# A change to a kernel

A Trainium2 kernel in raw Bass. Each change is traced through the code before it is run; then its result is given, and at the end why.

## The inputs

From the reference program:

~~~python
D_MODEL = 1024
BATCH = 1
SEQ = 256
DEPTH = 2
DH = 64
QBLK = 128
NSA_HEADS = 8
NSA_GROUPS = 2
NSA_R = NSA_HEADS // NSA_GROUPS
L_CMP = 32
D_CMP = 16
CMP_HIDDEN = 128
L_SLC = 64
N_SEL = 8
WINDOW = 512
MLA_HEADS = 4
MLA_NOPE = 64
MLA_ROPE = 32
MLA_V = 64
MLA_Q_LORA = 384
MLA_KV_LORA = 128
ROPE_THETA = 10000.0
FOX_HEADS = 4
XA_HEADS = 4
MEM_LEN = 256
D_FF = 4 * D_MODEL
T5_BUCKETS = 32
T5_MAX_DIST = 128
NSA_W = NSA_HEADS * DH
NSA_KV = NSA_GROUPS * DH
MLA_W = MLA_HEADS * MLA_V
FOX_W = FOX_HEADS * DH
XA_W = XA_HEADS * DH
IN_SIZES = (NSA_W, NSA_KV, NSA_KV, NSA_KV, NSA_KV, NSA_KV, NSA_KV, 3 * NSA_HEADS,
            MLA_Q_LORA, MLA_KV_LORA, MLA_ROPE,
            FOX_W, FOX_W, FOX_W, FOX_HEADS)
N_IN = sum(IN_SIZES)
DN_ALPHA = (2 * DEPTH) ** 0.25
DN_BETA = (8 * DEPTH) ** -0.25
LN_EPS = 1e-5
RMS_EPS = 1e-6
NEG = -1e30
FORCE = 1e4
BRANCH_W = D_MODEL // 2
N_BRANCHES = 3
POOL_WINDOWS = (2, 4, 8, 16)
POOL_GROUPS = 4
RET_HEADS = 4
RET_CHUNK = 128
def setup_inputs(seed=0):
    out = dict(first_inputs(seed))
    for name, value in second_inputs(seed + 1).items():
        if name != "x":
            out[name + "_2"] = value
    return out
def setup_inputs(seed=0):
    import zlib
    import numpy as np
    out = dict(_drawn_inputs(seed))
    spreads = {}
    factors = {'cmp_pe': 6.588,
     'mla_q_norm': 8.0,
     'mla_kv_norm': 8.0,
     'b_ada_2': 4.66,
     'pool_scale_2': 3.999,
     'ret_norm_g_2': 6.827,
     'rwkv_w2_2': 7.319,
     'rwkv_a0_2': 7.826,
     'rwkv_k_k_2': 3.738,
     'rwkv_k_a_2': 3.877,
     'rwkv_ln_w_2': 7.105,
     'rwkv_ln_b_2': 43.423}
    for name, (base, spread) in spreads.items():
        noise = np.random.default_rng([zlib.crc32(name.encode()), seed]).standard_normal(out[name].shape)
        drawn = base * np.exp(spread * noise) if base else spread * noise
        out[name] = __import__('jax').numpy.asarray(drawn.astype(out[name].dtype))
    for name, factor in factors.items():
        out[name] = (out[name] * factor).astype(out[name].dtype)
    return out
~~~

## The kernel

This version passes the check below. Parts that the changes do not touch are left out, as marked.

~~~python
import collections
from contextlib import ExitStack
import numpy as np
import concourse.bass as bass
from concourse import mybir
F32 = mybir.dt.float32
I32 = mybir.dt.int32
F32R = mybir.dt.float32r
ALU = mybir.AluOpType
ACT = mybir.ActivationFunctionType
AX = mybir.AxisListType.X
L = 2
NEG = -1e30
ALPHA = float(4 ** 0.25)
PW = 2048
RAW, SPLIT = 3, 2
EH = float(np.exp(-0.5))
def offsets(items):
    table, at = {}, 0
# ... lines 20 to 62 left out
PLAN = [(l, key, NARROW.get(key, PW)) for part in (FIRST, SECOND) for l in range(L) for key in part.split()]
PIECE = {(l, key): n for n, (l, key, width) in enumerate(PLAN)}
# ... lines 65 to 69 left out
    l, key, width = PLAN[n]
    if key in WINDOWED:
        return key in POOL_LOW
    return key[0] in "hbo" and key != "h0_0" or key == "rw0" or (key, l) == ("rw6", 1)
def ahead(n):
    l, key, width = PLAN[n]
    if key in ("misc", "fq", "fk", "fv", "xq", "xo", "dn3_3") or key[0:2] in ("rw", "rq", "rk", "rv", "rg", "pg", "wg") \
# ... lines 77 to 88 left out
    def now(self):
        return self.sem, self.n
    def mark(self, *name):
        self.table[name if len(name) > 1 else name[0]] = (self.sem, self.n)
# ... lines 93 to 102 left out
    def wait_ge(self, sem, n):
        if self.met.get(id(sem), 0) < n:
            self.met[id(sem)] = n
            self.e.wait_ge(sem, n)
# ... lines 107 to 118 left out
    def take(self, w, *name, keep=False):
        b = self.order.pop(0)
        for sem, n in self.freed.get(self.held[b], {}).values():
            w.wait_ge(sem, n)
        self.held[b] = name
        self.where[name] = b
        if not keep:
            self.order.append(b)
        return self.tiles[b]
    def give(self, *name):
        self.order.append(self.where[name])
    def __getitem__(self, name):
        return self.tiles[self.where.get(name, 0)]
    def free(self, name, at):
        self.freed.setdefault(name, {})[id(at[0])] = at
def v(ap, **k):
    names = list(k)
    return ap.rearrange("p (" + " ".join(names) + ") -> p " + " ".join(names), **{a: b for a, b in k.items() if b})
def f32(a):
    return a.bitcast(F32)
class Mem:
    def __init__(self, nc, ctx):
# ... lines 141 to 144 left out
            return [v(stack.enter_context(nc.sbuf_tensor(name + h, [128, n], F32R))[:, :], **dims) for h in "hl"]
        self.ring = ctx.enter_context(nc.sbuf_tensor("ring", [128, RAW, PW], F32))
        self.parts = [[ctx.enter_context(nc.sbuf_tensor(f"part{i}{h}", [128, PW], F32R))[:, :] for h in "hl"]
                      for i in range(SPLIT)]
        self.X = pair(ctx, "X", k=8, n=256)
        self.cg = cg = sb(ctx, "cg", CGN)
        G = lambda n: cg[:, CGO[n][0]:CGO[n][1]]
        self.ident, self.blk, self.ui, self.negh, self.one, self.valid = (
            G(n) for n in ("ident", "blk", "ui", "negh", "one", "valid"))
        self.hsel = v(G("hsel"), c=4, h=8)
        x = sb(ctx, "x", 2048)
        self.x3 = v(x, t=2, c=1024)
        self.small = sb(ctx, "small", 160)
        self.adac = sb(ctx, "adac", 48)
        self.ci = sb(ctx, "ci", 16)
# ... lines 160 to 164 left out
        self.cst = v(sb(ctx, "cst", 36 * L), l=L, c=36)
        s1 = ExitStack()
        S = lambda n, c: sb(s1, n, c)
        self.hid = hid = S("hid", 6144)
        self.xTr = v(hid[:, 4096:6144], k=8, n=256)
        self.toep = v(hid[:, 2048:4096], h=8, k=256)
# ... lines 171 to 173 left out
        self.bias = v(S("bias", 2048), h=8, k=256)
# ... lines 175 to 180 left out
        self.mg = v(rows, k=8, n=256)
# ... lines 182 to 198 left out
        self.A1 = pair(s1, "A", k=8, n=256)
        self.raws = [S("raw0", 512), S("raw1", 512)]
# ... lines 201 to 208 left out
        self.Pr = [S(f"Pr{i}", 512) for i in range(3)]
# ... lines 210 to 218 left out
        self.xk = v(self.K4.rearrange("p t h d -> p (t h d)")[:, 0:512], c=2, n=256)
        s1.close()
        s2 = ctx.enter_context(ExitStack())
        S = lambda n, c: sb(s2, n, c)
        self.c2 = c2 = S("c2", C2O["dm"][0])
# ... lines 224 to 226 left out
        self.v2b = S("v2b", 1024)
        self.grow = S("grow", 1024)
# ... lines 229 to 258 left out
class Zone:
    def __init__(self, Z):
        z = lambda a, n: Z[:, a * 512:(a + n) * 512]
        self.rq3, self.rv3, self.rk3, self.u3 = (v(z(2 * i, 2), t=2, c=512) for i in range(4))
        self.xs = v(z(10, 4), t=2, c=1024)
        self.turn = [z(14, 1), z(15, 1)]
        self.ee = v(z(10, 2), c=4, n=256)
        self.praw = z(12, 2)[:, 0:514].rearrange("p (c n) -> p c n", c=2)
        self.wa = z(14, 1)[:, 0:256]
        self.n8 = z(15, 1)[0:8, 0:256]
        self.qTr = v(z(8, 2), h=4, n=256)
# ... lines 270 to 297 left out
    return u[2] == (3 if u[0][0] == "n" else 1)
STAT = {"n0": 0, "n1": 1, "m": 2, "x": 2, "f": 3}
# ... lines 300 to 305 stand in the diff
    return out
def jobs2():
    names = [f"{n}{j}" for n in ("rq", "rk", "u", "rv", "rg", "pg", "wg") for j in range(2)]
    names += [f"h{b}_{j}" for b in range(3) for j in range(4)] + ["pr"]
    return [[n] for n in names + [f"bw{b}_{hf}" for b in range(2) for hf in range(2)]]
PROJ_T = {"fq": "fq", "fk": "fk", "q0": "nq0", "q1": "nq1", "ks": "kskw"}
PROJ_N = {"misc": "misc", "fv": "fv", "cq0": "cq0", "cq1": "cq1", "vs": "vsvw"}
# ... lines 313 to 326 left out
class Engines:
    def __init__(self, nc, ctx, A, out):
        sem = lambda n: ctx.enter_context(nc.semaphore(n))
        self.A, self.out = A, out
        self.mem = Mem(nc, ctx)
        self.psum = Psum([ctx.enter_context(nc.psum_tensor(f"ps{i}", [128, 512], F32)) for i in range(8)])
# ... lines 333 to 339 stand in the diff
        self.restart()
    def restart(self):
        self.psum.restart()
        self.tensor = Signal(self.sems["tensor"], self.done)
# ... lines 344 to 346 left out
    def raw(self, n):
# ... lines 348 to 350 left out
def tensor_program(w, K):
    e, M, P, ps, at, done = w.e, K.mem, K.tensor, K.psum, K.at, K.done
    ident, ui, X = M.ident, M.ui, M.X
    def mm(o, a, b, st, sp):
        return e.matmul(o, a, b, start=st, stop=sp)
    def mm3(o, a, b, st, sp):
        mm(o, a[0], b[0], st, False)
        mm(o, a[0], b[1], False, False)
        return mm(o, a[1], b[0], False, sp)
    def turn(o, a):
        return e.transpose(o, a, ident[0:a.shape[0], 0:a.shape[0]])
    def weights(l, key):
        n = PIECE[l, key]
        if key.startswith(PLAIN):
            w.wait_ge(*at["piece", n])
            return K.raw(n)
        w.wait_ge(*at["low", n, 0])
        w.wait_ge(*at["low", n, 1])
        return K.part(n)
    def gemmT(l, name, key, xT, x_at, widths=(128, 128), nk=8, k0=0, ncol=256, col0=0, frees=True):
        n = PIECE[l, key]
        hl = [v(h[:, 0:nk * ncol], k=nk, c=ncol) for h in weights(l, key)]
# ... lines 373 to 383 left out
    def gemmN(l, name, key, xT, x_at, ncol=256):
        n = PIECE[l, key]
        hl = [v(h, k=8, c=ncol) for h in weights(l, key)]
        t = ps.take(w, name, l)
        for i in range(2):
            for k in range(8):
                w.wait_ge(*at[x_at + (k // 2,)])
                last = mm3(t[:, i * 256:i * 256 + ncol], [h[:, k, i * 128:(i + 1) * 128] for h in xT],
# ... lines 392 to 397 stand in the diff
            for step in x_at[c // 4]:
                w.wait_ge(*at[step])
            for m in range(2):
# ... lines 401 to 413 stand in the diff
        tok = slice(i * 128, (i + 1) * 128)
        if kind[0] == "n":
            r = slice(64 * (h // 4), 64 * (h // 4) + 64)
# ... lines 417 to 446 left out
        nt, S = key_tiles(u), M.Sr[slot(l, u)]
# ... lines 448 to 475 left out
    def job1(l, name):
        if name in PROJ_T:
            gemmT(l, name, PROJ_T[name], X, xkey(l))
        elif name in PROJ_N:
# ... lines 480 to 485 stand in the diff
            w.wait_ge(*at["toep"])
            for i in range(4):
                t = ps.take(w, "bias", i)
                mm(t[:, :], M.hid[:, 520:648], M.toep[:, 2 * i:2 * i + 2, :], True, True).then_inc(*P("bias", i))
# ... lines 490 to 498 left out
        elif name in ("h0", "h1"):
# ... lines 500 to 570 left out
    def turn_out(l, c):
# ... lines 572 to 575 left out
        for m in range(2):
            for i in range(2):
                a, q, _ = srcs[c + m]
                last = turn(t[:, (m * 2 + i) * 128:(m * 2 + i + 1) * 128], a[:, i, q * 128:(q + 1) * 128])
        last.then_inc(*P("OT", c // 2, l))
    def mixer(l):
# ... lines 582 to 603 left out
        for j in range(4):
            gemmT(l, ("br", 0, j), f"br{j // 2}", M.A1, ("OT", l), nk=4, ncol=512, col0=256 * (j % 2), frees=j % 2 == 1)
        for bq in (2, 1):
            for j in range(4):
# ... lines 608 to 618 stand in the diff
        attention(l, "x")
# ... lines 620 to 622 left out
        for m in range(2):
# ... lines 624 to 656 stand in the diff
    for l in range(L):
# ... lines 658 to 705 left out
        for _ in range(4):
# ... lines 707 to 730 left out
        for src, n in ((M.bt, "bN"), (M.kt, "kN")):
# ... lines 732 to 903 left out
    for l in range(L):
# ... lines 905 to 910 left out
        P.mark("end2", l)
        jobs.rest()
        P.mark("PR read", l)
        for j in range(4):
# ... lines 915 to 921 stand in the diff
    X, x3, xh3, small, ui = M.X, M.x3, M.xh3, M.small, M.ui
# ... lines 923 to 925 left out
    def split_to(n):
        while state["split"] <= min(n, len(PLAN) - 1):
            m = state["split"]
            state["split"] += 1
            if m in SPLIT_NO and not low_on_pool(m):
                raw, (hi, lo), c = K.raw(m), K.part(m), PLAN[m][2] // 2
                for h in range(2):
                    w.wait_ge(*at["hi", m, h])
                    e.tensor_tensor(lo[:, h * c:h * c + c], raw[:, h * c:h * c + c], f32(hi[:, h * c:h * c + c]),
                                    ALU.subtract).then_inc(*V("low", m, h))
    def use(l, key):
        split_to(ahead(PIECE[l, key]))
    def bank(*name):
        w.wait_ge(*done[name if len(name) > 1 else name[0]])
        return ps[name]
    def low(raw, hl, *name):
        return e.tensor_tensor(hl[1], raw, f32(hl[0]), ALU.subtract).then_inc(*V(*name))
# ... lines 943 to 964 stand in the diff
        w.wait_ge(*at["rstd", name, l])
        e.scalar_tensor_tensor(out=s[:, 0:1], in0=s[:, 26:27], scalar=-1.0, in1=s[:, 31:32], op0=ALU.mult,
                               op1=ALU.mult).then_inc(*V("shift", name, l))
        for h in range(2):
# ... lines 969 to 971 left out
            else:
                w.wait_ge(*done["T", f"ln{n - 1}", l, 3])
                w.wait_ge(*at["x", f"ln{n - 1}", l])
            e.tensor_scalar(xh3[:, 0, c], x3[:, 0, c], s[:, 24:25], s[:, 30:31], ALU.subtract,
                            ALU.mult).then_inc(*V("xh", 0, h, name, l))
    def norm_turned(l, n):
        name = f"ln{n}"
        lo = V1N * l
        g = M.v1[:, lo + V1O["lng"][0] + 8 * n:lo + V1O["lng"][0] + 8 * n + 8]
        b = M.v1[:, lo + V1O["lnb"][0] + 8 * n:lo + V1O["lnb"][0] + 8 * n + 8]
        after("v1")
        turned(("T", name, l), ("X", name, l), g, b, M.raws)
    def turned(src, dst, g, b, raws):
# ... lines 985 to 1004 stand in the diff
        a, b = M.rt[:, 0, 0:nh], M.rt[:, 1, 0:nh]
        w.wait_ge(*V.now())
        e.tensor_tensor(a, s4, rc[:, i, :].unsqueeze(1).unsqueeze(1).to_broadcast([128, nh, 2, 16]), ALU.mult).then_inc(*V())
        e.tensor_tensor(b, s4, rs[:, i, :].unsqueeze(1).unsqueeze(1).to_broadcast([128, nh, 2, 16]), ALU.mult).then_inc(*V())
# ... lines 1009 to 1031 left out
    def soften(l, u):
# ... lines 1033 to 1037 left out
        S, b = M.Sr[slot(l, u)][:, :, 0:nk], v(t[:, :], j=2, k=256)[:, :, 0:nk]
        scale = float(96 ** -0.5) if u[0] == "m" else 0.125
# ... lines 1040 to 1046 left out
        e.tensor_reduce(column(M.nmv, u), S, AX, ALU.max, negate=True).then_inc(*V("max", u, l))
    def close(l, u):
        kind, i, _ = u
# ... lines 1050 to 1107 left out
    def cmp_proj(l, s_):
# ... lines 1109 to 1118 left out
        for g in range(2):
            src = M.dup[:, s_, g, 0:1]
# ... lines 1121 to 1153 left out
        elif name in PROJ_N:
# ... lines 1155 to 1158 left out
        elif name in ("cmpk", "cmpv"):
            cmp_proj(l, int(name == "cmpv"))
        elif name in ("h0", "h1"):
# ... lines 1162 to 1166 left out
                e.tensor_copy(M.bias[:, 2 * i:2 * i + 2, :], bank("bias", i)[:, :]).then_inc(*V("bias", i))
# ... lines 1168 to 1243 left out
        e.tensor_tensor(v(M.xtmp, h=8, d=64), v(t[:, :], h=8, d=64), ri.unsqueeze(2).to_broadcast([128, 8, 64]),
                        ALU.mult).then_inc(*V())
# ... lines 1246 to 1252 left out
    def mixer(l):
# ... lines 1254 to 1280 left out
        for bq in (0, 2, 1):
            for j in range(4):
# ... lines 1283 to 1293 left out
                else:
                    tmp = M.Pr[k % 2]
# ... lines 1296 to 1299 left out
                    e.tensor_tensor(m, m, tmp, ALU.add).then_inc(*V("merged", bq, j, l))
# ... lines 1301 to 1304 left out
        for j in range(4):
            use(l, f"mix{j}")
            if j == 0:
                w.wait_ge(*at["memhi", l])
                low(M.memT, M.A1, "mem", l, 0)
                for q in range(1, 4):
                    V.mark("mem", l, q)
            if (l, j) == (0, 0):
# ... lines 1313 to 1319 stand in the diff
        use(l, "xv")
        t = bank("xv", l)
# ... lines 1322 to 1325 left out
        attention(l, "x")
        w.wait_ge(*at["xOThi", l])
# ... lines 1328 to 1336 stand in the diff
        small_, cs, tmp = small, M.cs, M.Pr[0]
        after("pos")
# ... lines 1339 to 1360 left out
        w.wait_ge(*V.now())
        e.tensor_scalar(rr, rr, -1.0, float(np.pi / 2), ALU.mult, ALU.add).then_inc(*V("turned angles"))
# ... lines 1363 to 1372 stand in the diff
        e.tensor_scalar(c[:, 16:24], c[:, 16:24], 0.25, None, ALU.mult).then_inc(*V())
        e.tensor_scalar(c[:, 24:28], second_vectors(l, "w0"), 0.5, None, ALU.mult).then_inc(*V())
        e.tensor_scalar(c[:, 28:32], second_vectors(l, "a0"), 0.5, None, ALU.mult).then_inc(*V())
        e.tensor_scalar(c[:, 32:36], second_vectors(l, "ka"), -1.0, 1.0, ALU.mult, ALU.add).then_inc(*V("cst", l))
    def mlp(l):
        for g in range(4):
            for j in range(4 * g, 4 * g + 4):
                use(l, f"up{j}")
                raw = M.raws[j % 2]
                hv = v(raw, c=2, n=256)
# ... lines 1383 to 1412 stand in the diff
            return
        w.wait_ge(*at["rows", 2, l])
        for i, h in ((1, 0), (1, 1), (0, 1)):
            c = slice(512 * h, 512 * h + 512)
            w.wait_ge(*at["xh", i, h, "ln2", l])
            e.tensor_tensor(x3[:, i, c], xh3[:, i, c], M.rows[:, c], ALU.mult).then_inc(*V())
# ... lines 1419 to 1435 left out
    def rms(first):
        if first:
            q4 = v(small[:, 36:40], i=2, h=2)
            w.wait_ge(*at["squares"])
            e.tensor_tensor(sc2[:, 2:4], q4[:, :, 0], q4[:, :, 1], ALU.add).then_inc(*V())
            w.wait_ge(*V.now())
# ... lines 1442 to 1448 stand in the diff
        w.wait_ge(*V.now())
# ... lines 1450 to 1506 left out
    def prepare(l, jobs):
# ... lines 1508 to 1517 left out
        c_ = M.cst[:, l, :]
# ... lines 1519 to 1731 left out
    for l in range(L):
# ... lines 1733 to 1745 left out
            merge(l, 2, hf)
# ... lines 1747 to 1764 stand in the diff
    for i in range(2):
        e.scalar_tensor_tensor(out=x3[:, i, :], in0=x3[:, i, :], scalar=sc2[:, 4 + i:5 + i], in1=M.fgr, op0=ALU.mult,
                               op1=ALU.mult).then_inc(*V("out", i))
def scalar_program(w, K):
    e, M, S, ps, at, done = w.e, K.mem, K.scalar, K.psum, K.at, K.done
    X, x3, xh3, small = M.X, M.x3, M.xh3, M.small
    state = {"split": 0}
    def act(o, a, f, **k):
        return e.activation(o, a, f, **k)
    def copy(o, a):
        return e.activation(o, a, ACT.Copy)
    def split_to(n):
        while state["split"] <= min(n, len(PLAN) - 1):
            m = state["split"]
            state["split"] += 1
            if m in SPLIT_NO:
                raw, hi, c = K.raw(m), K.part(m)[0], PLAN[m][2] // 2
# ... lines 1782 to 1788 left out
    def bank(*name):
        w.wait_ge(*done[name if len(name) > 1 else name[0]])
        return ps[name]
# ... lines 1792 to 1794 left out
    def layernorm(l, n):
# ... lines 1796 to 1799 left out
        else:
            w.wait_ge(*done["T", f"ln{n - 1}", l, 3])
            w.wait_ge(*at["x", f"ln{n - 1}", l])
        for h in range(2):
            c = slice(512 * h, 512 * h + 512)
# ... lines 1805 to 1821 stand in the diff
        b = M.v1[:, lo + V1O["lnb"][0] + 8 * n:lo + V1O["lnb"][0] + 8 * n + 8]
        w.wait_ge(*at["v1"])
        turned(("T", f"ln{n}", l), ("X", f"ln{n}", l), g, b, M.raws)
    def turned_weights(l, u):
        t = bank("pT", u, l)
        old = three_before(l, u)
        if old:
            w.wait_ge(*done["pv", old[0], old[1]])
        c = 2 * key_tiles(u) * 128
        copy(M.Pr[slot(l, u)][:, 0:c], t[:, 0:c]).then_inc(*S("pT", u, l))
# ... lines 1832 to 1854 left out
        act(az, az, ACT.Exp, scale=-1.0).then_inc(*S())
        w.wait_ge(*at["cg"])
        w.wait_ge(*S.now())
        act(az, az, ACT.Ln, bias=M.one).then_inc(*S("softplus", l))
# ... lines 1859 to 1880 left out
        elif name in PROJ_N:
# ... lines 1882 to 1885 left out
        elif name in ("cmpk", "cmpv"):
            use(l, name)
        elif name in ("h0", "h1"):
# ... lines 1889 to 1954 left out
    def cross(l):
# ... lines 1956 to 1963 left out
        copy(M.A1[0][:, 0:2, :], v(bank("xOT", l)[:, :], c=2, n=256)).then_inc(*S("xOThi", l))
# ... lines 1965 to 1967 left out
    def mlp(l):
        for g in range(4):
            for j in range(4 * g, 4 * g + 4):
                use(l, f"up{j}")
# ... lines 1972 to 1978 stand in the diff
                copy(M.A1[0][:, 2 * (j % 4):2 * (j % 4) + 2, :], hv).then_inc(*S("hhi", j, l))
            for j in range(4):
                use(l, f"dn{j}_{g}")
                if (l, g, j) == (0, 1, 0):
                    w.wait_ge(*at["angles"])
                    act(M.cs[:, 1], v(M.Pr[0][:, 0:128], t=2, d=64), ACT.Sin).then_inc(*S())
                    w.wait_ge(*at["turned angles"])
                    act(M.cs[:, 0], v(M.Pr[0][:, 128:256], t=2, d=64), ACT.Sin).then_inc(*S("cs"))
# ... lines 1987 to 2034 left out
    def prepare(l, jobs):
# ... lines 2036 to 2043 left out
        c_ = M.cst[:, l, :]
# ... lines 2045 to 2084 left out
        act(ee, M.cu, ACT.Exp, scale=-1.0).then_inc(*S("e-", l))
# ... lines 2086 to 2090 left out
        for n, dst in (("bN", M.bN), ("kN", M.kN)):
# ... lines 2092 to 2131 left out
def gpsimd_program(w, K):
    e, M, G, ps, at, done, A, here = w.e, K.mem, K.gpsimd, K.psum, K.at, K.done, K.A, K.here
    x3, xh3, small, sc2 = M.x3, M.xh3, M.small, M.sc2
# ... lines 2135 to 2152 left out
    def job1(l, name):
        key = PROJ_T.get(name) or PROJ_N.get(name) or {"h0": "w1k", "h1": "w1v", "up": "uq"}.get(name, name)
        if (l, key) in PIECE:
# ... lines 2156 to 2169 left out
    def mixer(l):
        steps = fills(l)
# ... lines 2172 to 2176 left out
        if l == 0:
# ... lines 2178 to 2181 left out
            src = bass.AP(tensor=row.tensor, offset=row.offset, ap=[[1, 128], [512, 8], [1, 256]])
# ... lines 2183 to 2187 left out
        root(small[:, 36:40], small[:, 36:40], 4).then_inc(*G("crstd", l))
# ... lines 2189 to 2192 left out
            use(l, f"br{b}")
        w.wait_ge(*at["merged", l])
# ... lines 2195 to 2214 stand in the diff
        mixer(l)
        layernorm(l, 0)
        use(l, "xk")
        use(l, "xv")
        norm_rows(l, 0)
        use(l, "xq")
# ... lines 2221 to 2229 stand in the diff
    w.wait_ge(*at["rows", 2, L - 1])
    w.wait_ge(*at["xh", 0, 0, "ln2", L - 1])
    e.tensor_tensor(x3[:, 0, 0:512], xh3[:, 0, 0:512], M.rows[:, 0:512], ALU.mult).then_inc(*G())
    w.wait_ge(*G.now())
    e.tensor_tensor(x3[:, 0, 0:512], x3[:, 0, 0:512], M.rows[:, 1024:1536], ALU.add).then_inc(*G("x", 0, 0, "fast"))
# ... lines 2235 to 2243 left out
        for src, n in ((Z.rq3, "rq"), (Z.rk3, "rk")):
# ... lines 2245 to 2269 left out
    for l in range(L):
# ... lines 2271 to 2282 left out
        for _ in range(5):
            jobs.fill()
        w.wait_ge(*at["bt a", l])
        c_, ka = M.cst[:, l, 32:36], V2N * l + V2O["ka"][0]
# ... lines 2287 to 2326 left out
def sync_program(w, K):
    e, M, at, done, A, here = w.e, K.mem, K.at, K.done, K.A, K.here
    state = {"piece": 0}
    def load_to(n):
        while state["piece"] <= min(n, len(PLAN) - 1):
            m = state["piece"]
            state["piece"] += 1
            if m >= RAW:
                if m - RAW in SPLIT_NO:
                    w.wait_ge(*at["low", m - RAW, 1])
                else:
                    w.wait_ge(*done["piece", m - RAW])
            l, key, width = PLAN[m]
            e.dma_start(K.raw(m), A["w"][PK[l, key], :, 0:width]).then_inc(*here[f"piece{m % RAW}"]("piece", m))
    def load(name, dst, src, *step):
        e.dma_start(dst, src).then_inc(*here[name](*(step or (name,))))
# ... lines 2343 to 2353 left out
    for l in range(L):
        load_to(PIECE[l, "fv"] + 2)
        if l == 0:
            load("x", M.x3, A["x"])
# ... lines 2358 to 2370 stand in the diff
        for n in ("ar a", "e-", "kd", "bt a"):
            w.wait_ge(*at[n, l])
        load("late", M.late, A["c2"][:, C2O["dm"][0]:C2N], "late", l)
    load_to(PIECE[L - 1, "out2"])
    w.wait_ge(*done["end2", L - 1])
# ... lines 2376 to 2383 left out
def build(nc, A, out):
    with ExitStack() as ctx:
        K = Engines(nc, ctx, A, out)
        for program in (tensor_program, vector_program, scalar_program, gpsimd_program, sync_program):
            program(Port(Count()), K)
        K.at, K.done = ({k: a for k, a in t.items() if a[0] is not None} for t in (K.at, K.done))
# ... lines 2390 to 2392 left out
        def _(e):
            tensor_program(Port(e), K)
        @block.vector
        def _(e):
            vector_program(Port(e), K)
        @block.scalar
        def _(e):
            scalar_program(Port(e), K)
        @block.gpsimd
        def _(e):
            gpsimd_program(Port(e), K)
        @block.sync
        def _(e):
            sync_program(Port(e), K)
def constants():
    f = np.float32
    P = 128
    p = np.arange(P)
    cg = np.zeros((P, CGN), f)
    def put(arr, table, name, val):
        arr[:, table[name][0]:table[name][1]] = np.asarray(val, f).reshape(val.shape[0], -1) if hasattr(val, "shape") else val
# ... lines 2414 to 2450 left out
    c2 = np.zeros((P, C2N), f)
# ... lines 2452 to 2472 left out
        M = ((j[:, None] <= i[None, :]) & (j[:, None] > i[None, :] - w)) / np.minimum(i + 1, w)[None, :] \
# ... lines 2474 to 2480 left out
def host_layout(I):
    cg, c1, c2, oh = constants()
# ... lines 2483 to 2487 left out
    def put(l, key, m):
        a = kc(m)
        W[PK[(l, key)], :, 0:a.shape[1]] = a
# ... lines 2491 to 2495 left out
    v2b = np.zeros((L, 128, 1024), f)
    cat = lambda *a: np.concatenate(a, axis=1)
    for l in range(L):
# ... lines 2499 to 2503 left out
        for key, c in (("cmpk", wi[:, nkc]), ("cmpv", wi[:, nvc])):
# ... lines 2505 to 2511 left out
        put(l, "w1k", I["cmp_w1"][l, 0]); put(l, "w1v", I["cmp_w1"][l, 1])
        for b in range(3):
            for j in range(4):
                put(l, f"g{b}_{j}", I["w_gate"][l][:, b * 1024 + j * 256:b * 1024 + (j + 1) * 256])
# ... lines 2516 to 2530 stand in the diff
        for n, key in enumerate(("u", "pg", "rq", "rk", "rv", "rg")):
            for j in range(2):
                put(l, f"{key}{j}", w2[:, r[n] + j * 256:r[n] + (j + 1) * 256])
# ... lines 2534 to 2559 left out
        for n, key in (("w0", "rwkv_w0_2"), ("a0", "rwkv_a0_2"), ("kk", "rwkv_k_k_2"), ("ka", "rwkv_k_a_2"),
                       ("lnw", "rwkv_ln_w_2"), ("lnb", "rwkv_ln_b_2")):
# ... lines 2562 to 2572 left out
def kernel(**inputs):
# ... lines 2574 to 2578 left out
    A = {}
    for k, a in arrays.items():
        A[k] = nc.dram_tensor(f"in_{k}", a.shape, _mybir.dt.from_np(a.dtype), kind="ExternalInput").ap()
# ... lines 2582 to 2586 left out
~~~

## The check

Each version is built for the chip and then run in the instruction-level simulator with its race detector on. The run must end, and the outputs must be finite and agree with the reference within bounds. A version can fail by a data race, a semaphore race, a deadlock, NaN or inf, wrong values, a read of memory that it has not written, or a refusal by the build. The simulator fills memory that was never written with NaN and refuses most reads of bytes that still belong to an earlier tile.

## Change 1, to the kernel above

~~~diff
--- before.py
+++ after.py
@@ -300,6 +300,7 @@
 def fills(l):
     steps = {"f": "cq0|cq1|q0|q1|ks|vs", "n": "cmpk|cmpv|g0_0 h0|latents|g0_1 h1|up|g0_2|kc|g0_3 cs0|turn|g1_0 cT0|cv0 cs1|"
                                               "g1_1|cT1|g1_2 cv1||g1_3|", "m": "g2_0 OT0|OT1|g2_1 OT3||g2_2|g2_3"}
+    steps["x"] = "ada2|ada3|ada4|ada5|ada6|ada7"
     out = {kind: [s.split() for s in text.split("|")] for kind, text in steps.items()}
     if l == 0:
         out["f"][3].append("bias")
@@ -333,7 +334,7 @@
         self.scr = nc.dram_tensor("scr", (8, 512), F32, kind="Internal").ap()
         self.sems = {n: sem(n + "_done") for n in ("tensor", "vector", "scalar", "gpsimd")}
         arrivals = ["xT0", "xT1", "cg", "c", "v2", "pos", "freq", "c1", "v1", "oh", "x", "memT", "late", "fg", "rows",
-                    "c2", "v2b", "scr", "toep", "out0", "out1", "ada0", "ada1"] + [f"piece{i}" for i in range(RAW)]
+                    "c2", "v2b", "scr", "toep", "out0", "out1", "ada0", "ada1", "ada2"] + [f"piece{i}" for i in range(RAW)]
         self.sems |= {n: sem(n + "_here") for n in arrivals}
         self.at = collections.defaultdict(lambda: (None, 0))
         self.done = collections.defaultdict(lambda: (None, 0))
@@ -392,6 +393,34 @@
                            [h[:, k, :] for h in hl], k == 0, k == 7)
         last.then_inc(*P(name, l))
         P.mark("piece", n)
+    def wide(l, name, key, j, xT, x_at, first=True, last=True):
+        ch, kh = j // 2, j % 2
+        hl = [v(h, k=4, c=512) for h in weights(l, key)]
+        for i in range(2):
+            t = ps.take(w, name, i, ch, l, keep=True) if first and kh == 0 else ps[name, i, ch, l]
+            for k in range(4):
+                w.wait_ge(*at[x_at + ((4 * kh + k) // 2,)])
+                m = mm3(t[:, :], [h[:, 4 * kh + k, i * 128:(i + 1) * 128] for h in xT], [h[:, k, :] for h in hl],
+                        first and kh == 0 and k == 0, last and kh == 1 and k == 3)
+            if last and kh == 1:
+                m.then_inc(*P(name, i, ch, l))
+                ps.give(name, i, ch, l)
+        if not (last and kh == 1):
+            m.then_inc(*P())
+        P.mark("piece", PIECE[l, key])
+    def ada(l, j):
+        if j == 0:
+            ps.take(w, "ada", l, keep=True)
+            w.wait_ge(*at["c act"])
+        t, o = ps["ada", l], 2048 * (j % 3)
+        w.wait_ge(*at["ada", l, j])
+        for m in range(2):
+            for k in range(8):
+                c = o + 256 * k + 128 * m
+                last = mm(t[:, 2 * j + m:2 * j + m + 1], M.hid[:, c:c + 128], M.ci[:, k:k + 1], k == 0, k == 7)
+        last.then_inc(*P("ada", l, j))
+        if j == 11:
+            ps.give("ada", l)
     def turn_x(src, name, *x_at):
         for c in range(0, 8, 2):
             t = ps.take(w, *name, c // 2)
@@ -401,13 +430,6 @@
                 for i in range(2):
                     last = turn(t[:, (m * 2 + i) * 128:(m * 2 + i + 1) * 128], src[:, i, (c + m) * 128:(c + m + 1) * 128])
             last.then_inc(*P(*name, c // 2))
-    def ada_column(l, j):
-        t = ps.take(w, "ada", l, j)
-        w.wait_ge(*at["ada sum", l, j])
-        o = 4096 + 256 * (j % 6)
-        for m in range(2):
-            last = mm(t[:, m:m + 1], M.hid[:, o + 128 * m:o + 128 * m + 128], M.one, True, True)
-        last.then_inc(*P("ada", l, j))
     def queries(l, u, j):
         kind, i, p = u
         h = pair_heads(u)[j]
@@ -480,6 +502,8 @@
             gemmN(l, name, PROJ_N[name], X, xkey(l), ncol=64 if name == "misc" else 256)
         elif name in ("cmpk", "cmpv"):
             gemmT(l, name, name, X, xkey(l))
+        elif name[0:3] == "ada":
+            ada(l, int(name[3]))
         elif name[0] == "g":
             gemmT(l, name, name, X, xkey(l))
         elif name == "bias":
@@ -608,11 +632,13 @@
                 gemmT(l, ("br", bq, j), f"br{bq + 1}", M.A1, ("OT", l), nk=2, k0=2 + 2 * bq, ncol=1024, col0=256 * j,
                       frees=j == 3)
         for j in range(4):
-            gemmN(l, ("mix", j), f"mix{j}", X, ("mg", l))
+            wide(l, "mix", f"mix{j}", j, X, ("mg", l))
     def cross(l):
         gemmT(l, "xk", "xk", M.A1, ("mem", l))
         gemmN(l, "xv", "xv", M.A1, ("mem", l))
         turn_x(M.xh3, ("T", "ln0", l), *[[("xh", 0, h, "ln0", l), ("xh", 1, h, "ln0", l)] for h in range(2)])
+        ada(l, 0)
+        ada(l, 1)
         gemmT(l, "xq", "xq", X, ("X", "ln0", l))
         for n in ("xk", "xv", "xq"):
             w.wait_ge(*at[n, l])
@@ -624,33 +650,27 @@
             for i in range(2):
                 last = turn(t[:, (m * 2 + i) * 128:(m * 2 + i + 1) * 128], M.accm[:, i, m * 128:(m + 1) * 128])
         last.then_inc(*P("xOT", l))
+        ada(l, 8)
         hl = [v(h, k=2, c=1024) for h in weights(l, "xo")]
         w.wait_ge(*at["xOT", l])
-        for j in range(4):
-            t = ps.take(w, "xo", j, l)
-            for i in range(2):
+        for i in range(2):
+            for ch in range(2):
+                t = ps.take(w, "xo", i, ch, l)
                 for k in range(2):
-                    last = mm3(t[:, i * 256:(i + 1) * 256], [h[:, k, i * 128:(i + 1) * 128] for h in M.A1],
-                               [h[:, k, j * 256:(j + 1) * 256] for h in hl], k == 0, k == 1)
-            last.then_inc(*P("xo", j, l))
+                    last = mm3(t[:, :], [h[:, k, i * 128:(i + 1) * 128] for h in M.A1],
+                               [h[:, k, ch * 512:(ch + 1) * 512] for h in hl], k == 0, k == 1)
+                last.then_inc(*P("xo", i, ch, l))
         P.mark("piece", PIECE[l, "xo"])
+        ada(l, 9)
     def mlp(l):
         turn_x(M.xh3, ("T", "ln1", l), *[[("xh", 0, h, "ln1", l), ("xh", 1, h, "ln1", l)] for h in range(2)])
+        ada(l, 10)
+        ada(l, 11)
         for g in range(4):
             for j in range(4 * g, 4 * g + 4):
                 gemmT(l, ("up", j), f"up{j}", X, ("X", "ln1", l))
             for j in range(4):
-                hl = [v(h, k=8, c=256) for h in weights(l, f"dn{j}_{g}")]
-                tt = [ps.take(w, "dn", j, g, i, l) for i in range(2)]
-                for k in range(8):
-                    w.wait_ge(*at["h", 4 * g + k // 2, l])
-                    for i in range(2):
-                        last = mm3(tt[i][:, 0:256], [h[:, k, i * 128:(i + 1) * 128] for h in M.A1], [h[:, k, :] for h in hl],
-                                   k == 0, k == 7)
-                last.then_inc(*P("dn", j, g, l))
-                P.mark("piece", PIECE[l, f"dn{j}_{g}"])
-                if 3 <= 4 * g + j < 15:
-                    ada_column(l, 4 * g + j - 3)
+                wide(l, "dn", f"dn{j}_{g}", j, M.A1, ("h", l, g), first=g == 0, last=g == 3)
         if l < L - 1:
             turn_x(M.xh3, ("T", "ln2", l), *[[("xh", 0, h, "ln2", l), ("xh", 1, h, "ln2", l)] for h in range(2)])
     w.wait_ge(*at["cg"])
@@ -915,7 +935,7 @@
             gemmT(l, ("bw", 2, j), f"bw2_{j // 2}", M.A2[l], ("A2", l), nk=4, ncol=512, col0=256 * (j % 2), frees=j % 2 == 1)
         P.mark("A2 read", l)
         for j in range(4):
-            gemmN(l, ("out", j), f"out{j}", X, ("mg2", l))
+            wide(l, "out", f"out{j}", j, X, ("mg2", l))
     P.mark("end")
 def vector_program(w, K):
     e, M, V, ps, at, done = w.e, K.mem, K.vector, K.psum, K.at, K.done
@@ -943,22 +963,20 @@
     def copy_out(l, name, dst, src):
         e.tensor_copy(dst, src).then_inc(*V(name, l))
         ps.free((name, l), V.now())
-    def residual(l, name, j, t, scale, *gone):
-        o = x3[:, :, j * 256:(j + 1) * 256]
-        e.scalar_tensor_tensor(out=o, in0=o, scalar=scale, in1=v(t[:, :], t=2, c=256), op0=ALU.mult,
-                               op1=ALU.add).then_inc(*V())
-        ps.free(name, V.now())
-        for i in range(2):
-            w.wait_ge(*V.now())
-            stats(i, j)
-    def stats(i, j):
-        q = 64 + 24 * i + 6 * j
-        e.bn_stats(small[:, q:q + 6], x3[:, i, j * 256:(j + 1) * 256]).then_inc(*V())
+    def residual(l, name, i, ch):
+        o, t = x3[:, i, ch * 512:(ch + 1) * 512], bank(name, i, ch, l)
+        e.scalar_tensor_tensor(out=o, in0=o, scalar=ALPHA, in1=t[:, :], op0=ALU.mult, op1=ALU.add).then_inc(*V())
+        ps.free((name, i, ch, l), V.now())
+        w.wait_ge(*V.now())
+        stats(i, ch)
+    def stats(i, ch):
+        q = 64 + 24 * i + 6 * ch
+        e.bn_stats(small[:, q:q + 6], x3[:, i, ch * 512:(ch + 1) * 512]).then_inc(*V())
     def layernorm(l, n):
         s, name = small, f"ln{n}"
         w.wait_ge(*V.now())
         for i in range(2):
-            e.bn_aggr(s[:, 24 + 2 * i:26 + 2 * i], s[:, 64 + 24 * i:88 + 24 * i]).then_inc(*V())
+            e.bn_aggr(s[:, 24 + 2 * i:26 + 2 * i], s[:, 64 + 24 * i:76 + 24 * i]).then_inc(*V())
         w.wait_ge(*V.now())
         mv = v(s[:, 24:28], i=2, a=2)
         e.tensor_scalar(s[:, 28:30], mv[:, :, 1], 1e-5, None, ALU.add).then_inc(*V("var", name, l))
@@ -985,20 +1003,16 @@
         for c in range(0, 8, 2):
             raw = v(raws[(c // 2) % 2], c=2, n=256)
             hl = [h[:, c:c + 2, :] for h in X]
-            if c % 4 == 0:
-                t = bank(*src, c // 2)
-                for m in range(2):
-                    e.tensor_scalar(raw[:, m, :], t[:, m * 256:(m + 1) * 256], g[:, c + m:c + m + 1],
-                                    b[:, c + m:c + m + 1], ALU.mult, ALU.add).then_inc(*V())
-                ps.free((*src, c // 2), V.now())
-                w.wait_ge(*V.now())
-                e.tensor_copy(hl[0], raw).then_inc(*V())
-                w.wait_ge(*V.now())
-            else:
-                w.wait_ge(*at[("Xhi",) + dst + (c // 2,)])
+            t = bank(*src, c // 2)
+            if c >= 4:
+                w.wait_ge(*at[dst + (c // 2 - 2,)])
+            for m in range(2):
+                e.tensor_scalar(raw[:, m, :], t[:, m * 256:(m + 1) * 256], g[:, c + m:c + m + 1],
+                                b[:, c + m:c + m + 1], ALU.mult, ALU.add).then_inc(*V())
+            ps.free((*src, c // 2), V.now())
+            w.wait_ge(*at[("Xhi",) + dst + (c // 2,)])
+            w.wait_ge(*V.now())
             low(raw, hl, *dst, c // 2)
-            if c % 4 == 0:
-                w.wait_ge(*V.now())
     def rope(l, dst, src, i, nh, *name):
         rc, rs = (v(M.c1[:, C1O[n][0]:C1O[n][1]], t=2, d=16) for n in ("rcos", "rsin"))
         s4 = src.rearrange("p h (s d) -> p h s d", s=2)
@@ -1313,7 +1327,9 @@
                 w.wait_ge(*at["x"])
             if l and j == 0:
                 w.wait_ge(*at["x", "ln2", l - 1])
-            residual(l, (("mix", j), l), j, bank(("mix", j), l), ALPHA)
+            if j % 2:
+                for i in range(2):
+                    residual(l, "mix", i, j // 2)
     def cross(l):
         layernorm(l, 0)
         use(l, "xk")
@@ -1328,9 +1344,9 @@
         low(v(ps["xOT", l][:, :], c=2, n=256), [h[:, 0:2, :] for h in M.A1], "xOT", l)
         ps.free(("xOT", l), V.now())
         use(l, "xo")
-        for j in range(4):
-            t = bank("xo", j, l)
-            residual(l, ("xo", j, l), j, t, ALPHA)
+        for i in range(2):
+            for ch in range(2):
+                residual(l, "xo", i, ch)
         layernorm(l, 1)
         norm_turned(l, 1)
     def angles():
@@ -1363,10 +1379,11 @@
     def second_vectors(l, n):
         return M.v2[:, V2N * l + V2O[n][0]:V2N * l + V2O[n][1]]
     def small_constants(l):
-        am, c = M.adac[:, 24 * l:24 * l + 24], M.cst[:, l, :]
+        c = M.cst[:, l, :]
         after("v2")
-        w.wait_ge(*V.now())
-        e.tensor_tensor(c[:, 0:24], am, second_vectors(l, "bada"), ALU.add).then_inc(*V())
+        w.wait_ge(*done["ada", l, 11])
+        e.tensor_tensor(c[:, 0:24], ps["ada", l][:, 0:24], second_vectors(l, "bada"), ALU.add).then_inc(*V())
+        ps.free(("ada", l), V.now())
         w.wait_ge(*V.now())
         e.scalar_tensor_tensor(out=c[:, 8:16], in0=c[:, 8:16], scalar=1.0, in1=second_vectors(l, "ng"), op0=ALU.add,
                                op1=ALU.mult).then_inc(*V())
@@ -1383,30 +1400,17 @@
                 w.wait_ge(*at["relu", j, l])
                 e.tensor_tensor(hv, hv, hv, ALU.mult).then_inc(*V("square", j, l))
                 w.wait_ge(*at["hhi", j, l])
-                low(hv, [h[:, 2 * (j % 4):2 * (j % 4) + 2, :] for h in M.A1], "h", j, l)
+                low(hv, [h[:, 2 * (j % 4):2 * (j % 4) + 2, :] for h in M.A1], "h", l, g, j % 4)
             for j in range(4):
                 use(l, f"dn{j}_{g}")
-                w.wait_ge(*done["dn", j, g, l])
-                if g == 0:
-                    w.wait_ge(*at["x", "ln1", l])
-                for i in range(2):
-                    o = x3[:, i, j * 256:(j + 1) * 256]
-                    e.scalar_tensor_tensor(out=o, in0=o, scalar=ALPHA if g == 0 else 1.0, in1=ps["dn", j, g, i, l][:, 0:256],
-                                           op0=ALU.mult, op1=ALU.add).then_inc(*V("dn", j, g, i, l))
-                    ps.free(("dn", j, g, i, l), V.now())
-                if g == 3:
-                    w.wait_ge(*V.now())
-                    for i in range(2):
-                        stats(i, j)
+                if (g, j) == (0, 0):
+                    small_constants(l)
                 if (l, g, j) == (0, 1, 0):
                     angles()
-                if 3 <= 4 * g + j < 15:
-                    q = 4 * g + j - 3
-                    t = bank("ada", l, q)
-                    e.tensor_copy(M.adac[:, 24 * l + 2 * q:24 * l + 2 * q + 2], t[:, 0:2]).then_inc(*V())
-                    ps.free(("ada", l, q), V.now())
-                if (g, j) == (3, 2):
-                    small_constants(l)
+                if g == 3 and j % 2:
+                    w.wait_ge(*at["x", "ln1", l])
+                    for i in range(2):
+                        residual(l, "dn", i, j // 2)
         layernorm(l, 2)
         if l < L - 1:
             norm_turned(l, 2)
@@ -1442,7 +1446,7 @@
             return e.tensor_scalar(sc2[:, 2:4], sc2[:, 2:4], 1e-6, None, ALU.add)
         w.wait_ge(*V.now())
         for i in range(2):
-            e.bn_aggr(small[:, 24 + 2 * i:26 + 2 * i], small[:, 64 + 24 * i:88 + 24 * i]).then_inc(*V())
+            e.bn_aggr(small[:, 24 + 2 * i:26 + 2 * i], small[:, 64 + 24 * i:76 + 24 * i]).then_inc(*V())
         mv = v(small[:, 24:28], i=2, a=2)
         w.wait_ge(*V.now())
         e.tensor_tensor(sc2[:, 2:4], mv[:, :, 0], mv[:, :, 0], ALU.mult).then_inc(*V())
@@ -1747,18 +1751,20 @@
         otmp = [t.rearrange("p c n -> p (c n)") for t in (M.bt, M.kt)]
         for j in range(4):
             use(l, f"out{j}")
-            t = bank(("out", j), l)
-            tmp = v(otmp[j // 2][:, 512 * (j % 2):512 * (j % 2) + 512], t=2, c=256)
-            w.wait_ge(*at["grow", l])
-            e.tensor_tensor(tmp, v(t[:, :], t=2, c=256), M.grow[:, j * 256:(j + 1) * 256].unsqueeze(1).to_broadcast([128, 2, 256]),
-                            ALU.mult).then_inc(*V())
-            ps.free((("out", j), l), V.now())
-            o = x3[:, :, j * 256:(j + 1) * 256]
-            w.wait_ge(*V.now())
-            e.tensor_tensor(o, o, tmp, ALU.add).then_inc(*V())
-            w.wait_ge(*V.now())
+            if j % 2 == 0:
+                continue
+            ch = j // 2
             for i in range(2):
-                stats(i, j)
+                t = bank("out", i, ch, l)
+                tmp = otmp[ch][:, 512 * i:512 * i + 512]
+                w.wait_ge(*at["grow", l])
+                e.tensor_tensor(tmp, t[:, :], M.grow[:, ch * 512:(ch + 1) * 512], ALU.mult).then_inc(*V())
+                ps.free(("out", i, ch, l), V.now())
+                o = x3[:, i, ch * 512:(ch + 1) * 512]
+                w.wait_ge(*V.now())
+                e.tensor_tensor(o, o, tmp, ALU.add).then_inc(*V())
+                w.wait_ge(*V.now())
+                stats(i, ch)
     rms(False).then_inc(*V("rvar", L))
     w.wait_ge(*at["rrstd", L])
     w.wait_ge(*at["fg"])
@@ -1805,17 +1811,12 @@
             act(xh3[:, 1, c], x3[:, 1, c], ACT.Identity, scale=small[:, 31:32], bias=small[:, 0:1]).then_inc(
                 *S("xh", 1, h, name, l))
     def turned(src, dst, g, b, raws):
-        for c in (2, 6):
+        for c in range(0, 8, 2):
             t = bank(*src, c // 2)
-            raw = v(raws[1], c=2, n=256)
-            if c == 6:
-                w.wait_ge(*at[dst + (1,)])
             for m in range(2):
-                act(raw[:, m, :], t[:, m * 256:(m + 1) * 256], ACT.Identity, scale=g[:, c + m:c + m + 1],
-                    bias=b[:, c + m:c + m + 1]).then_inc(*S())
+                act(X[0][:, c + m, :], t[:, m * 256:(m + 1) * 256], ACT.Identity, scale=g[:, c + m:c + m + 1],
+                    bias=b[:, c + m:c + m + 1]).then_inc(*S(*(("Xhi",) + dst + (c // 2,))))
             ps.free((*src, c // 2), S.now())
-            w.wait_ge(*S.now())
-            copy(X[0][:, c:c + 2, :], raw).then_inc(*S(*(("Xhi",) + dst + (c // 2,))))
     def norm_turned(l, n):
         lo = V1N * l
         g = M.v1[:, lo + V1O["lng"][0] + 8 * n:lo + V1O["lng"][0] + 8 * n + 8]
@@ -1972,7 +1973,7 @@
                 t = bank(("up", j), l)
                 hv = v(M.raws[j % 2], c=2, n=256)
                 if j >= 2:
-                    w.wait_ge(*at["h", j - 2, l])
+                    w.wait_ge(*at["h", l, (j - 2) // 4, (j - 2) % 4])
                 act(hv, v(t[:, :], c=2, n=256), ACT.Relu).then_inc(*S("relu", j, l))
                 ps.free((("up", j), l), S.now())
                 w.wait_ge(*at["square", j, l])
@@ -2195,20 +2196,6 @@
         load_rows(l, 0)
         for j in range(4):
             use(l, f"mix{j}")
-    def ada_sum(l, j):
-        wt = v(M.hid[:, 2048 * (j % 2):2048 * (j % 2) + 2048], k=8, c=256)
-        o = 4096 + 256 * (j % 6)
-        w.wait_ge(*at["ada", l, j])
-        w.wait_ge(*at["c act"])
-        e.tensor_tensor(wt, wt, M.ci[:, 0:8].unsqueeze(2).to_broadcast([128, 8, 256]), ALU.mult).then_inc(*G())
-        w.wait_ge(*G.now())
-        e.tensor_tensor(wt[:, 0:4, :], wt[:, 0:4, :], wt[:, 4:8, :], ALU.add).then_inc(*G())
-        w.wait_ge(*G.now())
-        e.tensor_tensor(wt[:, 0:2, :], wt[:, 0:2, :], wt[:, 2:4, :], ALU.add).then_inc(*G())
-        if j >= 6:
-            w.wait_ge(*done["ada", l, j - 6])
-        w.wait_ge(*G.now())
-        e.tensor_tensor(M.hid[:, o:o + 256], wt[:, 0, :], wt[:, 1, :], ALU.add).then_inc(*G("ada sum", l, j))
     e.dma_start(M.v1, A["v1"]).then_inc(*here["v1"]("v1"))
     w.wait_ge(*at["cg"])
     for l in range(L):
@@ -2221,9 +2208,6 @@
         use(l, "xo")
         layernorm(l, 1)
         norm_rows(l, 1)
-        for g in range(3):
-            for j in range(4):
-                ada_sum(l, 4 * g + j)
         layernorm(l, 2)
         if l < L - 1:
             norm_rows(l, 2)
@@ -2358,13 +2342,13 @@
         load_to(PIECE[l, "br3"])
         w.wait_ge(*done["OT", 2, l])
         load("memT", M.memT, A["memT"], "memT", l)
+        load_to(PIECE[l, "mix3"])
+        w.wait_ge(*at["merged", l])
         for j in range(12):
-            load_to(PIECE[l, f"dn{j % 4}_{j // 4}"] + 4)
-            if j < 2:
-                w.wait_ge(*at["merged", l])
-            else:
-                w.wait_ge(*at["ada sum", l, j - 2])
-            load(f"ada{j % 2}", v(M.hid[:, 2048 * (j % 2):2048 * (j % 2) + 2048], k=8, c=256),
+            load_to(PIECE[l, "xk"] + (j if j < 4 else 3 + max(0, j // 2 - 3)))
+            if j > 2:
+                w.wait_ge(*done["ada", l, j - 3])
+            load("ada" + str(j % 3), v(M.hid[:, 2048 * (j % 3):2048 * (j % 3) + 2048], k=8, c=256),
                  v(A["w"][PK[l, f"ada{j}"]], k=8, c=256), "ada", l, j)
     for l in range(L):
         load_to(PIECE[l, "rv1"] + 3)
@@ -2516,15 +2500,17 @@
         put(l, "br0", I["w_br_nsa"][l][:, 0:512]); put(l, "br1", I["w_br_nsa"][l][:, 512:])
         put(l, "br2", I["w_br_mla"][l]); put(l, "br3", I["w_br_fox"][l])
         for j in range(4):
-            put(l, f"mix{j}", I["w_mix_out"][l][:, j * 256:(j + 1) * 256])
-            put(l, f"out{j}", I["w_out_2"][l][:, j * 256:(j + 1) * 256])
+            r_, c_ = slice(512 * (j % 2), 512 * (j % 2) + 512), slice(512 * (j // 2), 512 * (j // 2) + 512)
+            put(l, f"mix{j}", I["w_mix_out"][l][r_, c_])
+            put(l, f"out{j}", I["w_out_2"][l][r_, c_])
         put(l, "xq", I["xa_w_q"][l]); put(l, "xk", I["xa_w_kv"][l][:, 0:256]); put(l, "xv", I["xa_w_kv"][l][:, 256:])
         put(l, "xo", I["xa_w_o"][l])
         for j in range(16):
             put(l, f"up{j}", I["mlp_w_up"][l][:, j * 256:(j + 1) * 256])
         for j in range(4):
             for g in range(4):
-                put(l, f"dn{j}_{g}", I["mlp_w_down"][l][g * 1024:(g + 1) * 1024, j * 256:(j + 1) * 256])
+                at = g * 1024 + 512 * (j % 2)
+                put(l, f"dn{j}_{g}", I["mlp_w_down"][l][at:at + 512, 512 * (j // 2):512 * (j // 2) + 512])
         for j in range(12):
             put(l, f"ada{j}", I["w_ada_2"][l][:, j * 256:(j + 1) * 256])
         w2 = I["w_in_2"][l]
~~~

### Trace

1. Diff, in order.
- `fills` gains six "x" steps, ada2 to ada7. A semaphore `ada2_here` is added.
- Tensor gains `wide` (two kept banks per column half, 512 columns) and `ada` (one kept bank, 24 columns). `ada_column` goes. `mix`, `dn` and `out` use `wide`; `xo` uses 512 columns.
- Vector: `residual` and `stats` work per (i, ch). `bn_aggr` reads 12 columns. `turned` covers all four banks. `small_constants` reads PSUM and moves to (g, j) = (0, 0).
- Scalar: `turned` writes `X[0]` directly for all c, and the relu wait is renamed.
- Gpsimd loses `ada_sum`. Sync loads ada into three 2048-column slots of `hid`, earlier. The host repacks mix, out and dn.

2. Weight packing. For j = 3, `r_` is rows 512:1024 and `c_` is columns 512:1024. `wide` has kh = 1, ch = 1, and reads `h[:, 4 * kh + k, ...]` against `h[:, k, :]` with k=4, c=512. That is 2048 columns, the width of a piece. dn3_2 starts at 2048 + 512 = 2560, matching g = 2, kh = 1. Values agree.

3. Accumulation bits. In `wide` the only start is at `first and kh == 0 and k == 0`, once per bank, with all 512 columns written. For dn, g = 0 starts and g = 1..3 pass False throughout. Do `up` matmuls between them clear the bits? The Trainium skill on PSUM limits a clear to the bank written, and the dn banks are out of the ring through `keep=True`. In `ada`, each column has its own start. It clears bits of the bank and not data, and earlier columns are finished groups, so columns 0 to 23 survive.

4. Bank supply. dn takes (0,0), (1,0) at g = 0, j = 0 and (0,1), (1,1) at j = 2, and gives them at g = 3. Four remain for `up`. The ada bank is kept from cross until `ada(l, 11)`, before the first `up`, leaving seven for attention, xo and T ln1. Attention's takes are left out, and the printed lines show no need for eight. `take` looks up `held[b]`: names `("dn", i, ch, l)`, `("mix", ...)`, `("out", ...)`, `("xo", ...)` and `("ada", l)` each match their `free`.

5. Names. Tensor waits `("h", l, g)` plus (4kh+k)//2: 0..1 for kh = 0 and 2..3 for kh = 1. Vector signals `"h", l, g, j % 4`. Scalar waits `(j - 2) // 4, (j - 2) % 4`; for j = 4 this is (0, 2), which is h2. `("mg", l)` keeps its index form. `bank(name, i, ch, l)` meets `P(name, i, ch, l)`.

6. ada data path. `v(..., k=8, c=256)` places column 256k + c, and the matmul takes `o + 256 * k + 128 * m` against `M.ci[:, k:k + 1]`. The output goes to column 2j + m, the index adac had. `at["ada", l, j]` comes from the load and `c act` is waited at j = 0. `small_constants` waits `done["ada", l, 11]`, and its reader and the bank's next owner are tied by the new `free`.

7. hid reuse. Slot j % 3: ada3 overwrites ada0 after `done["ada", l, 0]`, and ada11 overwrites ada8 after done 8. Each semaphore has one load in flight, as the DMA page requires. The first loads wait `at["merged", l]`. They are earlier than before and now also cover 4096:6144. The readers of `xTr` and `toep` all come before merging. Whether some tile used in cross aliases `hid` is in left-out lines. At layer 1 the hidden writes follow tensor results issued after ada 11.

8. Could sync stop? j = 0..3 load xk, xv, xq, xo before any ada wait beyond `done` 0. xo needs only xk's raw slot. j = 4 and 5 wait ada1 and ada2. j = 8 loads up0, needing xv's slot, and j = 10 loads up1, needing xq's. ada8 needs done 5, inside attention. ada10 needs done 7 and ada11 needs done 8, which runs before xo. Each wait points to something earlier on tensor. `ahead`'s return is left out; one piece ahead of xo is up0, which comes before ada8, so it closes. Whether `attention` consumes the "x" list is also left out. The six steps match the six for "f" and "m".

9. Stats. `bn_stats` takes 512 elements into q = 64 + 24i + 6ch. For i = 1, ch = 1 that is 94:100, and the aggregate reads 88:100. Equal counts, no gap. Each `stats` follows `w.wait_ge(*V.now())`.

10. Residuals. dn now adds only at g = 3, j = 1 and 3, once with `ALPHA`, and waits `at["x", "ln1", l]`. ALPHA·x plus the whole sum equals the old four adds. For mix, the x waits at j = 0 precede the adds at j = 1.

11. `turned`. Scalar writes `X[0]` for both m and signals Xhi; the second signal is the recorded one. Vector makes its own raw, waits Xhi and `V.now()`, then subtracts. `raws[(c // 2) % 2]` is rewritten at c = 4 and 6 only after `at[dst + (c // 2 - 2,)]`. X's old readers precede the T transposes on tensor, whose completions are in order. Before up0 and up1 refill raws, tensor has waited X ln1 index 3, after vector's last low.

12. Is the same PSUM bank open to both engines in `turned`? Yes: both wait only `done` of T and then read. The PSUM page of the Trainium skill warns that ScalarE and VectorE reads of one bank and quadrant collide when simultaneous, even read against read. The old code split banks by c, so this exposure is new. No bytes are written by either read, so it is not a memory-order race. Whether the check flags concurrent reads is not shown. Both readers call `ps.free`, stored per semaphore, so the next writer waits for both.

13. Part two `out`. `tmp = otmp[ch][:, 512 * i:512 * i + 512]` gives four disjoint regions, and `grow` columns ch*512 match the bank. The product is waited before the add, and the add before stats. The piece marks follow every matmul of the piece.

14. Weighing. Values, bits, bank counts and waits close on printed lines. The riskiest new access is the paired read in `turned`: release is closed by the two `free` entries and `at[("Xhi",) + dst + (c // 2,)]` orders the low part, but the bank overlap stays possible. Left-out attention and aliasing lines add some doubt. The forecast is a pass, with a PSUM conflict as the main alternative.

Verdict before the run: it passes the check (chance of passing: 66 in 100).

### Result

The version failed with a data race.

~~~text
PsumBankConflict: PSUM bank conflict (core 0): Activation READ(ps3) and the earlier DVE READ(ps3) both use PSUM bank 3, partitions 0-31, and nothing orders them: the earlier instruction is DVE instruction #237 and engine Activation is only synchronized with DVE instructions through #233.
Prior Instruction I-13226 : DVE TensorScalarPtr out=[dt.float32@raw0_set+256:[[512, 128], [1, 256]]] in=[dt.float32@ps3_set+256:[[512, 128], [1, 256]], dt.float32@v1_set+41:[[432, 128], [1, 1]], dt.float32@v1_set+65:[[432, 128], [1, 1]]] op0=AluOpType.mult reverse0=False op1=AluOpType.add reverse1=False apply_transpose=False is_tensor_scalar_addr=False is_scalar_tensor_tensor=False is_tensor_tensor_scan=False negate_second_output=False  update:S[vector_done]++1
Current Instruction I-16028 : ACT Activation wait:S[tensor_done]>=148 out=[dt.float32r@Xh_set:[[2048, 128], [1, 256]]] in=[dt.float32@ps3_set:[[512, 128], [1, 256]], dt.float32@v1_set+64:[[432, 128], [1, 1]], dt.float32@v1_set+40:[[432, 128], [1, 1]], 0] func=ActivationFunctionType.Identity  update:S[scalar_done]++1
~~~

## Trying a fix

Step 12 found this: in `turned`, ps3 is read by DVE #237 (m = 1, `v1_set+41`) and by the Activation instruction (m = 0, `v1_set+64`), with Activation synchronized through #233 only. Moving vector's `Xhi` wait above its own reads orders each pair.

~~~diff
--- before.py
+++ after.py
@@ -1005,4 +1005,5 @@
             hl = [h[:, c:c + 2, :] for h in X]
             t = bank(*src, c // 2)
+            w.wait_ge(*at[("Xhi",) + dst + (c // 2,)])
             if c >= 4:
                 w.wait_ge(*at[dst + (c // 2 - 2,)])
@@ -1011,5 +1012,4 @@
                                 b[:, c + m:c + m + 1], ALU.mult, ALU.add).then_inc(*V())
             ps.free((*src, c // 2), V.now())
-            w.wait_ge(*at[("Xhi",) + dst + (c // 2,)])
             w.wait_ge(*V.now())
             low(raw, hl, *dst, c // 2)
~~~

Scalar signals `Xhi` after both of its reads of a bank, so vector's two reads follow them. Scalar's `turned` waits for no vector step inside the loop, so no cycle arises, and both `ps.free` records stay. The two engines may still work on different banks. No other printed pair reads one bank unordered. The remaining risk is a second fault in left-out lines, around `hid`, `raws` or the attention fills. Chance of passing: 80 in 100.

The patched version passed the check.

The run confirms that ordering the two reads of each T bank clears the report and that no second fault shows in the check; the patched version was not run on a chip. This cures the fault. It gives up the overlap of the two engines on one bank: scalar may go on to the next bank while vector reads. The two hunks are one move of a wait and were tested together.

## Why change 1 failed

The message, and the Trainium skill's PSUM page, require an order between two engines on one bank and quadrant, reads against reads included. Before the change each bank had one reader: vector under `if c % 4 == 0`, scalar in `for c in (2, 6)`. The page measured ScalarE-read with VectorE-read as `PSUM_COLLISION` with mostly wrong data, so overlapping reads would harm a chip.

The trace in hindsight. Step 12 found the exact pair and then let it go: "Whether the check flags concurrent reads is not shown." The failure list names a data race and does not mention bank conflicts, but the PSUM page that the step cites says that read against read collides. That made a reported conflict the outcome to expect before the run.

The step asked whether bytes were overwritten, and it leaned on the two `ps.free` entries, which protect only the following writer. Step 14 repeated this with "release is closed by the two `free` entries" and called the overlap merely "possible". Its claim that "waits close on printed lines" is false for this pair. No printed wait in `turned` orders the two reads of one bank, so the order is missing on every schedule, even where the reads do not meet in time.

The `Xhi` wait that step 14 names stood before `low`, after vector's reads. The same wait closes the fault in the patched version because it stands before them.

To carry over. When a change makes two engines access one PSUM bank in the same 32-partition quadrant, as reader or writer, look for a chain of waits, direct or through another engine, that orders the two accesses themselves. Disjoint columns, read-only access and a release covering both readers do not order them. Accesses in different banks, or in different quadrants of one bank, do not collide.
